# A change to a kernel

A Trainium2 kernel in raw Bass for eight cores. Each change is traced through the code before it is run; then its result is given, and at the end why.

## The inputs

From the reference program:

~~~python
D_MODEL = 1024
BATCH = 4
SEQ = 4096
DEPTH = 1
MEM_LEN = 256
POOL_WINDOWS = (2, 4, 8, 16)
POOL_GROUPS = 4
POOL_GROUP_DIM = D_MODEL // 8
POOL_WIDTH = POOL_GROUPS * POOL_GROUP_DIM
RET_HEADS = 4
RET_QK_DIM = D_MODEL // 8
RET_V_DIM = D_MODEL // 4
RET_QK_WIDTH = RET_HEADS * RET_QK_DIM
RET_V_WIDTH = RET_HEADS * RET_V_DIM
RET_CHUNK = 128
ROPE_BASE = 10000.0
XA_HEADS = 4
XA_HEAD_DIM = D_MODEL // 8
XA_WIDTH = XA_HEADS * XA_HEAD_DIM
N_BRANCHES = 3
IN_WIDTHS = (POOL_WIDTH, RET_QK_WIDTH, RET_QK_WIDTH, RET_V_WIDTH, RET_V_WIDTH, XA_WIDTH, N_BRANCHES * D_MODEL)
N_GROUPS = 4
EXPERTS_PER_GROUP = 8
TOP_K = 2
D_EXPERT = D_MODEL // 4
LN_EPS = 1e-5
ALPHA = (2.0 * DEPTH) ** 0.25
BETA = (8.0 * DEPTH) ** -0.25
kernel_name = 'hybrid_pool_retention_memory_hmoe'
~~~

The reference program's inputs, by name, type and shape, before any split over the cores:

~~~text
x: float32 [4, 4096, 1024]
mem: float32 [4, 256, 1024]
positions: int32 [4, 4096]
w_in: float32 [1, 1024, 7168]
w_pool_grp: float32 [1, 4, 128, 128]
pool_scale: float32 [1, 512]
ret_gn_w: float32 [1, 4, 256]
w_mem_kv: float32 [1, 1024, 1024]
w_br_pool: float32 [1, 512, 1024]
w_br_ret: float32 [1, 1024, 1024]
w_br_xa: float32 [1, 512, 1024]
w_out: float32 [1, 1024, 1024]
ln1_w: float32 [1, 1024]
ln1_b: float32 [1, 1024]
w_grp_router: float32 [1, 1024, 4]
b_grp_router: float32 [1, 4]
w_exp_router: float32 [1, 1024, 32]
b_exp_router: float32 [1, 32]
w_exp_gate: float32 [1, 4, 8, 1024, 256]
w_exp_up: float32 [1, 4, 8, 1024, 256]
w_exp_down: float32 [1, 4, 8, 256, 1024]
ln2_w: float32 [1, 1024]
ln2_b: float32 [1, 1024]
~~~

## The kernel

This version passes the check below. Parts that the changes do not touch are left out, as marked.

~~~python
from contextlib import ExitStack
import numpy as np
import concourse.bass as bass
import concourse.mybir as mybir
from concourse.bass_utils import run_bass_kernel_spmd
F32 = mybir.dt.float32
BF16 = mybir.dt.bfloat16
I32 = mybir.dt.int32
ALU = mybir.AluOpType
AF = mybir.ActivationFunctionType
AX = mybir.AxisListType
D = 1024
SEQ = 4096
T = 2048
NT = 16
# ... lines 16 to 21 left out
ALPHA = 2.0 ** 0.25
# ... lines 23 to 32 left out
def build_program():
# ... lines 34 to 36 left out
    x_own = din("x_own", [T, D])
# ... lines 38 to 65 left out
    with ExitStack() as es:
        def sb(name, shape, dt):
            return es.enter_context(nc.sbuf_tensor(name, list(shape), dt))
        def sem(name):
            return es.enter_context(nc.semaphore("s_" + name))
        A = sb("A", [128, 8, T], BF16)
        M = sb("M", [128, 8, T], BF16)
        ACC = sb("ACC", [128, NT, D], F32)
        RING = sb("RING", [128, NSLOT * 4096], BF16)
        ring = [RING[:, i * 4096:(i + 1) * 4096] for i in range(NSLOT)]
        UN = sb("UN", [128, 3072], F32)
        lnw = sb("lnw", [128, D], F32)
        lnb = sb("lnb", [128, D], F32)
# ... lines 79 to 116 left out
        S = h4(lnw[:])
        S_bf = [h4(lnb[:, i * 512:(i + 1) * 512].bitcast(BF16)) for i in range(2)]
        gnw = [x1Tlo[:].rearrange("p k c -> p (k c)").bitcast(F32), gates[:].rearrange("p t e -> p (t e)")[:, 0:512]]
        accb = ACC[:].rearrange("p t d -> p (t d)")
# ... lines 121 to 132 left out
        PB = [es.enter_context(nc.psum_tensor(f"pb{i}", [128, 1024], F32)) for i in range(4)]
        def bank(i):
            return PB[i // 2][:, (i % 2) * 512:(i % 2) * 512 + 512]
# ... lines 136 to 142 left out
        place_ap.append(UN[:, 0:2048].bitcast(BF16))
        tab_own = UN[:].rearrange("p (t c) -> p t c", t=NT)
# ... lines 145 to 148 left out
        wgrp_f = lnw[:, 0:512].rearrange("p (g d) -> p g d", g=4)
        wr32 = lnw[:, 512:800].rearrange("p (k n) -> p k n", k=8)
        wr_hif = lnb[:, 0:288].rearrange("p (k n) -> p k n", k=8)
# ... lines 152 to 162 left out
        exp_place = [RING[:, 6144:12288], RING[:, 18432:24576], Mb[:, 8192:14336], RING[:, 12288:18432], UN[:].bitcast(BF16), RING[:, 0:6144]]
# ... lines 164 to 213 left out
        s_ub, s_tail, s_ps, s_step, s_grp, s_yp, s_pool = sem("ub"), sem("tail"), sem("pooled"), sem("pstep"), sem("grp"), sem("yp"), sem("pool")
        s_mem, s_KmT, s_Vm, s_xqT, s_se, s_mx, s_ex = sem("mem"), sem("KmT"), sem("Vm"), sem("xqT"), sem("scores"), sem("max"), sem("exp_")
        s_rs, s_pn, s_pt, s_pT, s_pv, s_yx = sem("rs"), sem("pn"), sem("pt"), sem("pT"), sem("pv"), sem("yx")
        s_lnw, s_xo, s_x1d = sem("lnwb"), [sem(f"xo_yl{i}") for i in range(4)], [sem(f"x1d_out{i}") for i in range(4)]
        s_res, s_nmean, s_sq, s_s1, s_r1, s_nmr = sem("res"), sem("nmean"), sem("sq"), sem("s1"), sem("r1"), sem("nmr")
        s_nrm, s_lw, s_x1, s_hib, s_lob = sem("nrm"), sem("lw"), sem("x1"), sem("hib"), sem("lob")
# ... lines 220 to 225 left out
        s_yl = s_xo[0:3]
# ... lines 227 to 237 left out
        def act_table(e, which):
            e.wait_ge(s_tabd, 5 * which + 5)
            e.activation(out=tabs[1 - which][:, :, 0:128], in_=tmpA, func=AF.Sin, scale=float(-2.0 * np.pi)).then_inc(s_tab, 1)
            e.wait_ge(s_tab, 2 * which + 1)
            e.copy(out=tabs[1 - which][:, :, 128:192], in_=tabs[1 - which][:, :, 0:64]).then_inc(s_tab, 1)
        def dve_table(e, which, part):
# ... lines 244 to 248 left out
            if part == 1:
                e.tensor_scalar(out=tmpA[:, :, 64:128], in0=tmpA[:, :, 0:64], scalar1=0.25, scalar2=None, op0=ALU.add).then_inc(s_tabd, 1)
            elif part == 2:
                e.tensor_copy(out=tmpI, in_=tmpA).then_inc(s_tabd, 1)
            elif part == 3:
# ... lines 254 to 256 left out
        def dve_consts(e):
            e.memset(onesb[:], 1.0)
            e.memset(epsT[:, 0:1], LN_EPS)
            e.memset(epsA, LN_EPS / ALPHA ** 2)
# ... lines 261 to 335 left out
        def act_kd(e, t):
            e.wait_ge(s_kr, t + 1)
            for h in range(4):
                ins = e.activation(out=kd[:, t, h * 128:(h + 1) * 128], in_=pt12[t % 2][:, h, :], func=AF.Identity,
                                   scale=kdp[:, 4 * t + h:4 * t + h + 1])
# ... lines 341 to 363 left out
        def dve_prev_rot(e, t):
# ... lines 365 to 379 left out
            e.tensor_tensor(out=t12[:, :, 64:128], in0=pt34[:, :, 0:64], in1=pt34[:, :, 64:128], op=ALU.add).then_inc(s_kr, 1)
# ... lines 381 to 412 left out
        kqps, yps, vps = PB[0], h4(PB[1][:]), h4(PB[2][:])
# ... lines 414 to 420 left out
        def pe_two(e, t, pr, names, ready):
            for hf in range(2):
# ... lines 423 to 425 left out
                for k in range(8):
                    ins = e.matmul(PB[pr][:, hf * 512:(hf + 1) * 512], lhsT=xT[:, k, t * 128:(t + 1) * 128], rhs=wv[:, k, :],
# ... lines 428 to 485 left out
        def act_vd(e, t):
# ... lines 487 to 489 left out
            for h in range(4):
                ins = e.activation(out=vd[t % 2][:, h, :], in_=vps[:, h, :], func=AF.Identity, scale=kdec[:, h:h + 1])
            ins.then_inc(s_vd, 1)
        def act_yn(e, t):
# ... lines 494 to 496 left out
            for h in range(4):
                ins = e.activation(out=h4(yn)[:, h, :], in_=yps[:, h, :], func=AF.Identity, scale=rstd[:, h:h + 1], bias=nm[:, h:h + 1])
# ... lines 499 to 502 left out
        def act_own(e):
            act_S0(e)
            act_vd(e, 0)
            for t in range(NT):
# ... lines 507 to 519 left out
                e.activation(out=sg, in_=PB[0][:], func=AF.Silu).then_inc(s_sg, 1)
            act_Z(e, NT - 2)
            act_yn(e, NT - 1)
        def dve_rot(e, t):
            src = h8(PB[0][:])
# ... lines 525 to 540 left out
            e.tensor_tensor(out=qk[:, :, 64:128], in0=t34[:, :, 0:64], in1=t34[:, :, 64:128], op=ALU.add).then_inc(s_qkr, 1)
        def dve_norm(e, t):
# ... lines 543 to 553 left out
            e.tensor_tensor(out=ve, in0=mv[:, :, 1], in1=eps2, op=ALU.add).then_inc(s_nm, 1)
# ... lines 555 to 570 left out
        def dve_own(e):
# ... lines 572 to 574 left out
            for t in range(NT):
                if t > 0:
                    dve_norm(e, t - 1)
                if t + 1 < NT:
# ... lines 579 to 581 left out
                    for h in range(4):
                        ins = e.scalar_tensor_tensor(out=S[:, h, :], in0=S[:, h, :], scalar=GAMC[h], in1=vps[:, h, :], op0=ALU.mult, op1=ALU.add)
# ... lines 584 to 613 left out
        memT = UN[:, 0:1024].bitcast(BF16).rearrange("p (k m) -> p k m", k=8)
        KmT = UN[:, 1024:1536].bitcast(BF16).rearrange("p (h m) -> p h m", h=4)
        Vm = UN[:, 1536:2048].bitcast(BF16).rearrange("p (c n) -> p c n", c=2)
        sig1 = [UN[:, 2048 + i * 512:2560 + i * 512] for i in range(2)]
# ... lines 618 to 660 left out
        xqT = [h4(t_[:].bitcast(BF16)) for t_ in (lnw, lnb)]
        P = [h4(acc_f32(XA0, 1024)), h4(UN[:, 0:1024])]
        Pn = [acc_bf16(XA0 + 4096, 1024), UN[:, 2048:2560].bitcast(BF16)]
        pT = [acc_bf16(XA0 + 6144, 1024).rearrange("p (q s) -> p q s", q=8), UN[:, 2560:3072].bitcast(BF16).rearrange("p (q s) -> p q s", q=8)]
# ... lines 665 to 671 left out
        scps = h4(PB[1][:])
# ... lines 673 to 750 left out
        def pe_grp(e, i):
            e.wait_ge(s_ps, i + 1)
            if i > 0:
                e.wait_ge(s_yp, i)
# ... lines 755 to 782 left out
        def act_xq(e, n):
# ... lines 784 to 787 left out
            e.activation(out=xqT[g % 2][:, h, :], in_=bank(n % 2), func=AF.Copy, scale=XSC).then_inc(s_xqT, 1)
        def act_exp(e, i):
# ... lines 790 to 792 left out
            for h in range(4):
                ins = e.activation(out=P[i % 2][:, h, :], in_=scps[:, h, :], func=AF.Exp, bias=nmx[i % 2][:, h:h + 1], accum_out=sums[i % 2][:, h:h + 1])
# ... lines 795 to 800 left out
        def act_pool(e, i):
            gi, g = i // NG, i % NG
            e.wait_ge(s_u, i + 2)
            if i > 0:
                e.wait_ge(s_ps, i)
# ... lines 806 to 810 left out
        def act_tail(e, i):
            if i % NG < NG - 1:
                e.wait_ge(s_step, i + 1)
                e.wait_ge(s_ps, i + 1)
                e.copy(out=ub[0][:, 0:16], in_=ub[0][:, UW - 16:UW]).then_inc(s_tail, 1)
        def act_yp(e, i):
            gi, g = i // NG, i % NG
            e.wait_ge(s_grp, i + 1)
            e.activation(out=YP[:, gi, g * 512:(g + 1) * 512], in_=bank(7), func=AF.Identity, scale=pscale[:, gi:gi + 1]).then_inc(s_yp, 1)
# ... lines 820 to 865 left out
        def dve_pool(e, i):
            gi, g = i // NG, i % NG
            e.wait_ge(s_ub, i + 1)
            if i > 0:
                e.wait_ge(s_ps, i)
            cur = 0
            for s_ in range(gi + 1):
                sh = 1 << s_
                nxt = 1 if cur != 1 else 2
                ins = e.tensor_tensor(out=ub[nxt][:, sh:UW], in0=ub[cur][:, sh:UW], in1=ub[cur][:, 0:UW - sh], op=ALU.add)
# ... lines 876 to 878 left out
                cur = nxt
            ins.then_inc(s_step, 1)
            e.wait_ge(s_step, i + 1)
            if i > 0:
                e.wait_ge(s_grp, i)
            ins = e.scalar_tensor_tensor(out=pooled, in0=ub[cur][:, 16:UW], scalar=float(1.0 / WINS[gi]), in1=ub[0][:, 16:UW],
                                         op0=ALU.mult, op1=ALU.subtract)
            if g == 0:
                ins.then_inc(s_pool, 1)
                e.wait_ge(s_pool, own())
                e.tensor_tensor(out=ub[cur][:, 16:32], in0=ub[cur][:, 16:32], in1=invcnt[:, gi, :], op=ALU.mult).then_inc(s_pool, 1)
                e.wait_ge(s_pool, own())
                ins = e.tensor_tensor(out=pooled[:, 0:16], in0=ub[cur][:, 16:32], in1=ub[0][:, 16:32], op=ALU.subtract)
            ins.then_inc(s_ps, 1)
        def dve_xa(e):
            e.wait_ge(s_yn, NT)
            for i in range(18):
                if i < 16:
                    dve_max(e, i)
                if 1 <= i <= 16:
                    dve_pool(e, i - 1)
                if i < 16:
                    dve_rs(e, i)
                if i >= 2:
                    dve_pT(e, i - 2)
        sig = [acc_f32(XA0 + i * 2048, 512) for i in range(4)]
        tm = [acc_bf16(XA0 + 8192 + i * 1024, 512) for i in range(4)]
        def pe_gate02(e, n):
            it, br = n // 2, n % 2
            j, g = it // 4, it % 4
            gn = (("gt0a", "gt0b"), ("gt2a", "gt2b"))[br][it // 16]
            if it % 16 == 0:
                e.wait_ge(*landed(gn))
            if n >= 4:
                e.wait_ge(s_sig, n - 3)
            for k in range(8):
                ins = e.matmul(bank(n % 4), lhsT=w8(gn)[:, k, (j % 4) * 128:(j % 4) * 128 + 128], rhs=xT[:, k, g * 512:(g + 1) * 512],
                               start=(k == 0), stop=(k == 7))
            ins.then_inc(s_gt02, 1)
        def pe_merge02(e):
            e.wait_ge(s_yx, 16)
            e.wait_ge(s_yp, 16)
            e.wait_ge(*landed("wbp"))
            e.wait_ge(*landed("wbx"))
            for n in range(64):
                it, br = n // 2, n % 2
                j, g = it // 4, it % 4
                if n >= 4:
                    pe_gate02(e, n)
                    e.wait_ge(s_mm, n - 3)
                for k in range(4):
                    ins = e.matmul(bank(4 + n % 4), lhsT=w4(("wbp", "wbx")[br])[:, k, j * 128:(j + 1) * 128],
                                   rhs=(YP, YX)[br][:, k, g * 512:(g + 1) * 512], start=(k == 0), stop=(k == 3))
                ins.then_inc(s_br02, 1)
        def act_merge02(e):
            e.wait_ge(s_pn, 16)
            e.wait_ge(s_pt, 16)
            for n in range(64):
                e.wait_ge(s_gt02, n + 1)
                if n >= 4:
                    e.wait_ge(s_mm, n - 3)
                e.activation(out=sig[n % 4], in_=bank(n % 4), func=AF.Sigmoid).then_inc(s_sig, 1)
        def dve_merge02(e):
            e.wait_ge(s_yp, 16)
            e.wait_ge(s_ps, 16)
            for it in range(32):
                j, g = it // 4, it % 4
                cols = slice(g * 512, (g + 1) * 512)
                for br in range(2):
                    n = 2 * it + br
                    e.wait_ge(s_br02, n + 1)
                    e.wait_ge(s_sig, n + 1)
                    if it >= 2:
                        e.wait_ge((s_Ma, s_M)[br], it - 1)
                    e.tensor_tensor(out=tm[n % 4], in0=bank(4 + n % 4), in1=sig[n % 4], op=ALU.mult).then_inc(s_mm, 1)
                for br in range(2):
                    n = 2 * it + br
                    e.wait_ge(s_mm, n + 1)
                    if br == 1:
                        e.wait_ge(s_Ma, it + 1)
# ... lines 959 to 969 stand in the diff
        def logits(t):
            return bank(6 + t % 2)[:, 0:36]
# ... lines 972 to 994 stand in the diff
        def pe_out(e):
            e.wait_ge(*landed("wo0"))
            e.wait_ge(*landed("wo1"))
            e.wait_ge(s_mm, 64)
            e.wait_ge(s_M, 32)
            for s in range(NT + 4):
                if s < NT:
                    if s >= 2:
                        e.wait_ge(s_res, s - 1)
                    for hf in range(2):
                        for k in range(8):
                            ins = e.matmul(PB[s % 2][:, hf * 512:(hf + 1) * 512], lhsT=M[:, k, s * 128:(s + 1) * 128], rhs=wv_out[hf][:, k, :],
                                           start=(k == 0), stop=(k == 7))
                    ins.then_inc(s_ao, 1)
                t = s - 3
                if 0 <= t < NT:
                    e.wait_ge(s_hib, t + 1)
                    if t > 0:
                        e.wait_ge(s_x1T, t)
                    for k in range(8):
                        ins = e.transpose(out=tph[:, k, :], in_=hib[t % 4][:, k * 128:(k + 1) * 128], identity=identb[:])
                    ins.then_inc(s_tph, 1)
                    e.wait_ge(s_lob, t + 1)
                    if t > 0:
                        e.wait_ge(s_xlo, t)
                    for k in range(8):
                        ins = e.transpose(out=tpl[:, k, :], in_=lob[t % 2][:, k * 128:(k + 1) * 128], identity=identb[:])
                    ins.then_inc(s_tpl, 1)
                t = s - 4
                if t >= 0:
                    e.wait_ge(s_x1T, t + 1)
                    e.wait_ge(s_xlo, t + 1)
                    if t >= 2:
                        e.wait_ge(s_gate, t - 1)
                    for k in range(8):
                        e.matmul(logits(t), lhsT=x1T[t % 2][:, k, :], rhs=wr_hi[:, k, :], start=(k == 0), stop=False)
                        e.matmul(logits(t), lhsT=x1Tl[t % 2][:, k, :], rhs=wr_hi[:, k, :], start=False, stop=False)
                        ins = e.matmul(logits(t), lhsT=x1T[t % 2][:, k, :], rhs=wr_lo[:, k, :], start=False, stop=(k == 7))
                    ins.then_inc(s_rt, 1)
        def act_out(e):
            for s in range(NT + 3):
# ... lines 1036 to 1042 stand in the diff
                if t >= 0:
                    e.wait_ge(s_tph, t + 1)
                    if t >= 2:
                        e.wait_ge(s_rt, t - 1)
# ... lines 1047 to 1053 stand in the diff
                    if t >= 4:
                        e.wait_ge(s_tph, t - 3)
                        e.wait_ge(s_lob, t - 3)
                        e.wait_ge(s_x1d[t % 4], 16 * (t // 4))
                    e.copy(out=hib[t % 4], in_=ACC[:, t, :]).then_inc(s_hib, 1)
        def dve_out(e):
            for s in range(NT + 5):
                if s < NT:
# ... lines 1062 to 1068 stand in the diff
                t = s - 1
                if 0 <= t < NT:
# ... lines 1071 to 1077 stand in the diff
                    if t >= 2:
                        e.wait_ge(s_rt, t - 1)
                    e.tensor_copy(out=x1Tl[t % 2], in_=tpl).then_inc(s_xlo, 1)
                t = s - 5
                if t >= 0:
                    e.wait_ge(s_rt, t + 1)
                    e.tensor_tensor(out=gates[:, t, :], in0=logits(t), in1=br32[:], op=ALU.add).then_inc(s_gate, 1)
                if s < NT:
                    e.wait_ge(s_s1, s + 1)
                    e.reciprocal(out=r1, in_=s1).then_inc(s_r1, 1)
                    e.wait_ge(s_r1, s + 1)
                    e.tensor_scalar(out=nmr, in0=nmean, scalar1=r1, scalar2=None, op0=ALU.mult).then_inc(s_nmr, 1)
# ... lines 1090 to 1096 stand in the diff
                if t >= 2:
                    e.wait_ge(s_tpl, t - 1)
                e.tensor_tensor(out=lob[t % 2], in0=ACC[:, t, :], in1=hib[t % 4], op=ALU.subtract).then_inc(s_lob, 1)
        un = lambda o, n: UN[:, o:o + n]
        g3 = lambda o, n: un(o, NT * n).rearrange("p (t e) -> p t e", t=NT)
        bc3 = lambda a, n: a.unsqueeze(2).broadcast_to([128, NT, n])
        row3 = lambda a, n: a.unsqueeze(1).broadcast_to([128, NT, n])
        gmax, gsum, pgrp, gidx, m1, m2, i1, i2, e2 = [un(i * 16, 16) for i in range(9)]
        Lgs, oh, ge, tg = [g3(144 + i * 64, 4) for i in range(4)]
        sel, sel2, eq1, eq2, mk1, mk2 = [g3(400 + i * 128, 8) for i in range(6)]
        cntf, nbf, pfa, pfb, exf, Dv = [un(1168 + i * 32, 32) for i in range(6)]
        cnti = un(1360, 32).bitcast(I32)
        ecmp = un(1392, NDYN * 32).rearrange("p (j e) -> p j e", j=NDYN)
        edyn = un(2384, NDYN)
        pos, posi_, coli, ri, colf, rf = [un(2416 + i * 32, 32) for i in range(6)]
        posi_, coli, ri = [a_.bitcast(I32) for a_ in (posi_, coli, ri)]
        lst, ldd, ldst = [un(2608 + i * 64, NCOL) for i in range(3)]
        w1 = wk[:, 0:16]
        w2 = wk[:, 16:32]
        MK = m_bf16(0, 1024).rearrange("p (k t e) -> p k t e", k=2, t=NT)
        MM = m_bf16(2048, 512).rearrange("p (t e) -> p t e", t=NT)
        ga = m_f32(4096, 512).rearrange("p (t e) -> p t e", t=NT)
        gb = m_f32(6144, 512).rearrange("p (t e) -> p t e", t=NT)
        POS = m_f32(8192, 512).rearrange("p (t e) -> p t e", t=NT)
        PSEL = m_f32(10240, 1024).rearrange("p (k t e) -> p k t e", k=2, t=NT)
        E4M = m_f32(14336, 512)
        OR = m_bf16(16384, 32 * 128).rearrange("p (j r) -> p j r", j=32)
        OC = Ab[:, 8192:8192 + 32 * 2 * NCOL].rearrange("p (j c) -> p j c", j=32)
        NXG = 8
        XG = [Ab[:, i * 1024:(i + 1) * 1024] for i in range(NXG)]
        XGT = [Ab[:, 8192 + i * 1024:8192 + (i + 1) * 1024].rearrange("p (k s) -> p k s", k=8) for i in range(2)]
        sa = [Ab[:, 10240 + i * 512:10240 + (i + 1) * 512].bitcast(F32) for i in range(2)]
        hb = [Ab[:, 11264 + i * 256:11264 + (i + 1) * 256] for i in range(2)]
        hT = [Ab[:, 11776 + i * 256:11776 + (i + 1) * 256].rearrange("p (c s) -> p c s", c=2) for i in range(2)]
        yb = [m_f32(i * 4096, 1024) for i in range(4)] + [Ab[:, 12288 + i * 2048:12288 + (i + 1) * 2048].bitcast(F32) for i in range(2)]
        E4 = gates[:, :, 4:36].rearrange("p t (g e) -> p t g e", g=4)
        E4Mg = E4M.rearrange("p (t g e) -> p t g e", t=NT, g=4)
        E4Me = E4M.rearrange("p (t g e) -> p t e g", t=NT, g=4)
        io4 = row3(i4m, 4)
        io8 = row3(i8m, 8)
        rkps = bank(0)
        rk3 = rkps.rearrange("p (t e) -> p t e", t=NT)
        cps = bank(1)[:, 0:32]
        lps = bank(2)[:, 0:2 * NCOL]
        n_sort, n_cols = [0], []
        def step():
            n_sort[0] += 1
            return n_sort[0]
        def dve_sort(e):
            e.wait_ge(s_gate, NT)
            e.tensor_reduce(out=gmax, in_=Lg, axis=AX.X, op=ALU.max).then_inc(s_sort, 1)
            e.wait_ge(s_sort, step())
            e.tensor_tensor(out=Lgs, in0=Lg, in1=bc3(gmax, 4), op=ALU.subtract).then_inc(s_sort, 1)
            e.wait_ge(s_sort, step())
            e.scalar_tensor_tensor(out=tg, in0=Lgs, scalar=0.0, in1=io4, op0=ALU.is_equal, op1=ALU.mult).then_inc(s_sort, 1)
            e.wait_ge(s_sort, step())
            e.tensor_reduce(out=gidx, in_=tg, axis=AX.X, op=ALU.min).then_inc(s_sort, 1)
            e.wait_ge(s_sort, step())
            e.tensor_tensor(out=oh, in0=io4, in1=bc3(gidx, 4), op=ALU.is_equal).then_inc(s_sort, 1)
            e.wait_ge(s_sort, step())
            e.tensor_tensor(out=E4Mg, in0=E4, in1=oh.unsqueeze(3).broadcast_to([128, NT, 4, 8]), op=ALU.mult).then_inc(s_sort, 1)
            e.wait_ge(s_sort, step())
            e.tensor_reduce(out=sel, in_=E4Me, axis=AX.X, op=ALU.add).then_inc(s_sort, 1)
            e.wait_ge(s_sort, step())
            for src, m, eq, ii, mk in ((sel, m1, eq1, i1, mk1), (sel2, m2, eq2, i2, mk2)):
                if src is sel2:
                    e.scalar_tensor_tensor(out=sel2, in0=mk1, scalar=-1.0e30, in1=sel, op0=ALU.mult, op1=ALU.add).then_inc(s_sort, 1)
                    e.wait_ge(s_sort, step())
                e.tensor_reduce(out=m, in_=src, axis=AX.X, op=ALU.max).then_inc(s_sort, 1)
                e.wait_ge(s_sort, step())
                e.tensor_tensor(out=eq, in0=src, in1=bc3(m, 8), op=ALU.is_equal).then_inc(s_sort, 1)
                e.wait_ge(s_sort, step())
                e.tensor_tensor(out=eq, in0=eq, in1=io8, op=ALU.mult).then_inc(s_sort, 1)
                e.wait_ge(s_sort, step())
                e.tensor_reduce(out=ii, in_=eq, axis=AX.X, op=ALU.min).then_inc(s_sort, 1)
                e.wait_ge(s_sort, step())
                e.tensor_tensor(out=mk, in0=io8, in1=bc3(ii, 8), op=ALU.is_equal).then_inc(s_sort, 1)
                e.wait_ge(s_sort, step())
            ohb = oh.unsqueeze(3).broadcast_to([128, NT, 4, 8])
            for k, mk in ((0, mk1), (1, mk2)):
# ... lines 1177 to 1180 left out
            e.tensor_tensor(out=MM, in0=MK[:, 0], in1=MK[:, 1], op=ALU.add).then_inc(s_mk, 1)
            e.wait_ge(s_cnt, 1)
            e.tensor_scalar(out=cntf, in0=cps, scalar1=-128.0, scalar2=0.0, op0=ALU.add, op1=ALU.max).then_inc(s_sort, 1)
            e.wait_ge(s_sort, step())
            e.tensor_scalar(out=cnti, in0=cntf, scalar1=127.0, scalar2=None, op0=ALU.add).then_inc(s_sort, 1)
# ... lines 1186 to 1191 left out
            for i, sh in enumerate((1, 2, 4, 8, 16)):
                nxt = (pfa, pfb)[i % 2]
                e.tensor_copy(out=nxt[:, 0:sh], in_=cur[:, 0:sh])
                e.tensor_tensor(out=nxt[:, sh:32], in0=cur[:, sh:32], in1=cur[:, 0:32 - sh], op=ALU.add).then_inc(s_sort, 1)
# ... lines 1196 to 1200 left out
            e.scalar_tensor_tensor(out=Dv, in0=exf, scalar=128.0, in1=dbase, op0=ALU.mult, op1=ALU.add).then_inc(s_sort, 1)
# ... lines 1202 to 1204 left out
            e.tensor_tensor(out=gb, in0=rk3, in1=row3(e128, 32), op=ALU.add).then_inc(s_sort, 1)
            e.wait_ge(s_sort, step())
            e.tensor_tensor(out=POS, in0=ga, in1=gb, op=ALU.add).then_inc(s_sort, 1)
# ... lines 1208 to 1212 left out
            e.tensor_reduce(out=pos.rearrange("p (k t) -> p k t", k=2), in_=PSEL, axis=AX.X, op=ALU.add).then_inc(s_sort, 1)
# ... lines 1214 to 1235 left out
            e.scalar_tensor_tensor(out=ldst, in0=lps[:, NCOL:2 * NCOL], scalar=128.0, in1=ldd, op0=ALU.mult, op1=ALU.add).then_inc(s_sort, 1)
            e.wait_ge(s_sort, step())
            e.scalar_tensor_tensor(out=iyt[:], in0=lst, scalar=-1.0, in1=ldst, op0=ALU.add, op1=ALU.add).then_inc(s_sort, 1)
# ... lines 1239 to 1243 left out
            e.tensor_reduce(out=edyn, in_=ecmp, axis=AX.X, op=ALU.add).then_inc(s_sort, 1)
            e.wait_ge(s_sort, step())
            e.scalar_tensor_tensor(out=idw[:], in0=edyn, scalar=128.0, in1=pcol0.broadcast_to([128, NDYN]), op0=ALU.mult, op1=ALU.add).then_inc(s_idx, 1)
            e.wait_ge(s_exp, 1)
            e.tensor_reduce(out=gsum, in_=ge, axis=AX.X, op=ALU.add).then_inc(s_sort, 1)
# ... lines 1249 to 1252 left out
            e.tensor_scalar(out=w2, in0=e2, scalar1=1.0, scalar2=None, op0=ALU.add).then_inc(s_sort, 1)
# ... lines 1254 to 1256 left out
            e.scalar_tensor_tensor(out=w1, in0=w1, scalar=1.0 / ALPHA, in1=pgrp, op0=ALU.mult, op1=ALU.mult).then_inc(s_sort, 1)
# ... lines 1258 to 1342 left out
        def pe_down(e, u):
# ... lines 1344 to 1348 left out
            for hf in range(2):
                for fc in range(2):
                    ins = e.matmul(PB[1 + u % 2][:, hf * 512:(hf + 1) * 512], lhsT=hT[u % 2][:, fc, :],
# ... lines 1352 to 1364 left out
        def act_moe(e):
            for u in range(NU + 2):
# ... lines 1367 to 1378 left out
                if v >= 0:
# ... lines 1380 to 1382 left out
                    e.copy(out=yb[v % NYB][:, 0:512], in_=PB[1 + v % 2][:, 0:512]).then_inc(s_yA, 1)
# ... lines 1384 to 1390 left out
        def dve_moe(e):
            dve_xgt(e, 0)
            dve_xgt(e, 1)
            for u in range(NU + 2):
# ... lines 1395 to 1401 left out
                if v >= 0:
# ... lines 1403 to 1405 left out
                    e.tensor_copy(out=yb[v % NYB][:, 512:1024], in_=PB[1 + v % 2][:, 512:1024]).then_inc(s_yD, 1)
# ... lines 1407 to 1435 left out
        def act_final(e):
            for t in range(NT):
                sm, nmean, ss, sd, r_ = f_sm(t)
                e.wait_ge(s_fd, t + 1)
                e.activation(out=sqf, in_=ACC[:, t, :], func=AF.Square, bias=nmean, accum_out=ss).then_inc(s_fact, 1)
                e.wait_ge(s_fact, 2 * t + 1)
                e.activation(out=sd, in_=ss, func=AF.Sqrt, scale=1.0 / D, bias=epsA).then_inc(s_fact, 1)
        def dve_final(e):
            e.wait_ge(s_idx, 3)
            e.wait_ge(s_lnw, 64)
            for i in range(NT + 1):
                if i < NT:
                    a = ACC[:, i, :]
                    sm, nmean, ss, sd, r_ = f_sm(i)
                    e.wait_ge(s_yl[i % 3], 32 * (i // 3 + 1) + 64)
                    e.scalar_tensor_tensor(out=a, in0=YL[(i % 3) * 2], scalar=w1[:, i:i + 1], in1=a, op0=ALU.mult, op1=ALU.add).then_inc(s_fa, 1)
                    e.wait_ge(s_fa, 2 * i + 1)
                    e.scalar_tensor_tensor(out=a, in0=YL[(i % 3) * 2 + 1], scalar=w2[:, i:i + 1], in1=a, op0=ALU.mult, op1=ALU.add,
                                           accum_out=sm).then_inc(s_fa, 1)
                    e.wait_ge(s_fa, 2 * i + 2)
                    e.tensor_scalar(out=nmean, in0=sm, scalar1=-1.0 / D, scalar2=None, op0=ALU.mult).then_inc(s_fd, 1)
                if i > 0:
                    t = i - 1
                    o = ob[t % 4]
                    sm, nmean, ss, sd, r_ = f_sm(t)
# ... lines 1461 to 1463 left out
                    e.scalar_tensor_tensor(out=o, in0=ACC[:, t, :], scalar=nmean, in1=lnw[:], op0=ALU.add, op1=ALU.mult).then_inc(s_fw, 1)
# ... lines 1465 to 1467 left out
                    e.scalar_tensor_tensor(out=o, in0=o, scalar=r_, in1=lnb[:], op0=ALU.mult, op1=ALU.add).then_inc(s_fb, 1)
# ... lines 1469 to 1571 left out
        def sp_prog(e):
# ... lines 1573 to 1577 left out
            e.wait_ge(s_x1, NT)
            e.dma_start(out=lnw[:], in_=ln2_w.partition_broadcast(128)).then_inc(s_lnw, 16)
            e.dma_start(out=lnb[:], in_=ln2_b.partition_broadcast(128)).then_inc(s_lnw, 16)
# ... lines 1581 to 1664 left out
def kernel(x, mem, positions, w_in, w_pool_grp, pool_scale, ret_gn_w, w_mem_kv, w_br_pool, w_br_ret,
# ... lines 1666 to 1695 left out
    for c in range(8):
# ... lines 1697 to 1700 left out
        m["x_own"] = np.ascontiguousarray(x[b, hf * T:(hf + 1) * T])
# ... lines 1702 to 1714 left out
~~~

## The check

Each version is built for the chip and then run in the instruction-level simulator with its race detector on. The run must end, and the outputs must be finite and agree with the reference within bounds. A version can fail by a data race, a semaphore race, a deadlock, NaN or inf, wrong values, a read of memory that it has not written, or a refusal by the build. The simulator fills memory that was never written with NaN and refuses most reads of bytes that still belong to an earlier tile. The race detector takes semaphore waits and drains, with what follows from them, as order. Queue order serves between TensorE's matmuls and transposes, except in the row-tile case below; on another engine it does not order a compute instruction's write after an earlier compute instruction's read, whatever the distance. It also counts as data races, when nothing orders them, two engines on one PSUM bank and 32-partition quadrant, reads included; two matmuls from different row tiles of one tiling mode into one bank and quadrant; and two Pool instructions in which different Q7 cores both read or both write the same 16 partitions, the cores being counted from each operand's start partition. A wait on an engine's compute instruction covers its earlier compute instructions. Most reads of SBUF or PSUM bytes last written under another tensor's name are refused, padding included.

## Change 1, to the kernel above

~~~diff
--- before.py
+++ after.py
@@ -959,11 +959,11 @@
                     e.tensor_tensor(out=M[:, j, cols], in0=M[:, j, cols], in1=tm[n % 4], op=ALU.add).then_inc((s_Ma, s_M)[br], 1)
         wv_out = [w8("wo0"), w8("wo1")]
         xo = [Ab[:, i * 2048:(i + 1) * 2048].bitcast(F32) for i in range(4)]
+        xo_first = [ACC[:, NT - 1, :], UN[:, 2048:3072]]
         hib = [Ab[:, 8192 + i * 1024:8192 + (i + 1) * 1024] for i in range(4)]
         lob = [Ab[:, 12288 + i * 1024:12288 + (i + 1) * 1024] for i in range(2)]
         x1T = [Ab[:, 14336 + i * 1024:15360 + i * 1024].rearrange("p (k c) -> p k c", k=8) for i in range(2)]
         x1Tl = [x1Tlo[:], UN[:, 2560:3072].bitcast(BF16).rearrange("p (k c) -> p k c", k=8)]
-        sqo = UN[:, 2048:2560].bitcast(BF16)
         tph = bank_bf(4).rearrange("p (k c) -> p k c", k=8)
         tpl = bank_bf(5).rearrange("p (k c) -> p k c", k=8)
         Lg = gates[:, :, 0:4]
@@ -972,23 +972,29 @@
         def ln_small(t):
             o = 80 + t % 2 * 20
             return [small[:, o + i:o + i + 1] for i in range(6)]
+        def xo_of(t):
+            return xo_first[t] if t < 2 else xo[t % 4]
         def sp_xo(e, t):
-            if t >= 4:
+            if t >= 6:
                 e.wait_ge(s_x1, t - 3)
-            e.dma_start(out=xo[t % 4], in_=x_own[t * 128:(t + 1) * 128, :]).then_inc(s_xo[t % 4], 16)
+            e.dma_start(out=xo_of(t), in_=x_own[t * 128:(t + 1) * 128, :]).then_inc(s_xo[t % 4], 16)
         def sp_out(e):
             e.wait_ge(s_yx, 16)
             e.wait_ge(s_se, 16)
             e.dma_start(out=lnw[:], in_=ln1_w.partition_broadcast(128)).then_inc(s_lnw, 16)
             e.dma_start(out=lnb[:], in_=ln1_b.partition_broadcast(128)).then_inc(s_lnw, 16)
+            e.wait_ge(s_yp, 16)
+            e.wait_ge(s_ps, 16)
+            for t in range(2):
+                sp_xo(e, t)
             e.wait_ge(s_gt02, 64)
-            for t in range(4):
+            for t in range(2, 6):
                 sp_xo(e, t)
             e.wait_ge(s_br02, 64)
             for u in (0, 1, 3):
                 sp_expert(e, u)
             for t in range(NT):
-                if t + 4 < NT:
+                if 6 <= t + 4 < NT:
                     sp_xo(e, t + 4)
                 e.wait_ge(s_hib, t + 1)
                 e.dma_start(out=x1d[t * 128:(t + 1) * 128, :], in_=hib[t % 4]).then_inc(s_x1d[t % 4], 16)
@@ -1036,7 +1042,7 @@
                 if s < NT:
                     sm, nmean, ss, s1, r1, nmr = ln_small(s)
                     e.wait_ge(s_nmean, s + 1)
-                    e.activation(out=sqo, in_=xo[s % 4], func=AF.Square, bias=nmean, accum_out=ss).then_inc(s_sq, 1)
+                    e.activation(out=ACC[:, s, :], in_=xo_of(s), func=AF.Square, bias=nmean, accum_out=ss).then_inc(s_sq, 1)
                     e.wait_ge(s_sq, s + 1)
                     e.activation(out=s1, in_=ss, func=AF.Sqrt, scale=1.0 / D, bias=epsT[:, 0:1]).then_inc(s_s1, 1)
                 t = s - 3
@@ -1047,7 +1053,7 @@
                     e.copy(out=x1T[t % 2], in_=tph).then_inc(s_x1T, 1)
                 if s < NT:
                     e.wait_ge(s_nmr, s + 1)
-                    e.activation(out=xo[s % 4], in_=xo[s % 4], func=AF.Identity, scale=r1, bias=nmr).then_inc(s_nrm, 1)
+                    e.activation(out=xo_of(s), in_=xo_of(s), func=AF.Identity, scale=r1, bias=nmr).then_inc(s_nrm, 1)
                 t = s - 1
                 if 0 <= t < NT:
                     e.wait_ge(s_x1, t + 1)
@@ -1062,7 +1068,7 @@
                     sm, nmean, ss, s1, r1, nmr = ln_small(s)
                     e.wait_ge(s_ao, s + 1)
                     e.wait_ge(s_xo[s % 4], 16 * (s // 4 + 1))
-                    e.scalar_tensor_tensor(out=xo[s % 4], in0=xo[s % 4], scalar=ALPHA, in1=PB[s % 2][:], op0=ALU.mult, op1=ALU.add,
+                    e.scalar_tensor_tensor(out=xo_of(s), in0=xo_of(s), scalar=ALPHA, in1=PB[s % 2][:], op0=ALU.mult, op1=ALU.add,
                                            accum_out=sm).then_inc(s_res, 1)
                     e.wait_ge(s_res, s + 1)
                     e.tensor_scalar(out=nmean, in0=sm, scalar1=-1.0 / D, scalar2=None, op0=ALU.mult).then_inc(s_nmean, 1)
@@ -1071,7 +1077,7 @@
                     e.wait_ge(s_nrm, t + 1)
                     if t == 0:
                         e.wait_ge(s_lnw, 32)
-                    e.tensor_tensor(out=xo[t % 4], in0=xo[t % 4], in1=lnw[:], op=ALU.mult).then_inc(s_lw, 1)
+                    e.tensor_tensor(out=xo_of(t), in0=xo_of(t), in1=lnw[:], op=ALU.mult).then_inc(s_lw, 1)
                 t = s - 3
                 if 0 <= t < NT:
                     e.wait_ge(s_tpl, t + 1)
@@ -1090,7 +1096,7 @@
                 t = s - 1
                 if 0 <= t < NT:
                     e.wait_ge(s_lw, t + 1)
-                    e.tensor_tensor(out=ACC[:, t, :], in0=xo[t % 4], in1=lnb[:], op=ALU.add).then_inc(s_x1, 1)
+                    e.tensor_tensor(out=ACC[:, t, :], in0=xo_of(t), in1=lnb[:], op=ALU.add).then_inc(s_x1, 1)
         def pool_out(e):
             for t in range(NT):
                 e.wait_ge(s_hib, t + 1)
~~~

### Trace

1. The diff, hunk by hunk.
 - Views: `xo_first = [ACC[:, NT - 1, :], UN[:, 2048:3072]]` is added and `sqo` (UN 2048:2560, bf16) is removed. `x1Tl[1]` stays at UN 2560:3072.
 - `xo_of(t)` picks `xo_first` for t = 0, 1 and `xo[t % 4]` otherwise. `sp_xo` now waits on `s_x1` only from t = 6, and still increments `s_xo[t % 4]`.
 - `sp_out`: tiles 0 and 1 are loaded after `s_yp` 16 and `s_ps` 16, tiles 2 to 5 after `s_gt02` 64, and the loop loads from tile 6.
 - `act_out`: the Square's full output goes to `ACC[:, s, :]` in fp32, and its input is `xo_of(s)`. The normalisation runs in place on `xo_of(s)`.
 - `dve_out`: the residual, the multiply by `lnw` and the add of `lnb` use `xo_of`.

2. Load indices. Issues are t = 0, 1; then 2, 3, 4, 5; then in the loop `if 6 <= t + 4 < NT` gives 6 at loop t = 2 up to 15 at loop t = 11. Every tile is loaded once. The slots of `xo` are: t=2 slot 2, t=3 slot 3, t=4 slot 0, t=5 slot 1, t=6 slot 2. Tile 6 waits `s_x1` ≥ 3, which is the add of tile 2, the last read of slot 2. Tile 8 waits `s_x1` ≥ 5, so tile 4 has left slot 0. Tile 15 waits 12, so tile 11 has left slot 3. Slot reuse closes on `e.wait_ge(s_x1, t - 3)`.

3. Is the new Square destination free at s = 0? `ACC[:, 0, :]` may alias operands of the merge. ACT waits `s_nmean` ≥ 1. That is incremented by DVE after its wait on `s_ao` ≥ 1, and PE increments `s_ao` after its own branch matmuls and `e.wait_ge(s_mm, 64)`, `e.wait_ge(s_M, 32)`. DVE's own reads of `sig` and `tm` come earlier than its `s_nmean` instruction. So PE and DVE uses of the merge are ordered before the write, on every s.

4. Does the Square's write collide with the later x1 write to the same tile? DVE writes `ACC[:, t, :]` after `s_lw` ≥ t+1, and the `s_lw` multiply waits `s_nrm` ≥ t+1. ACT's normalisation follows the Square and waits on `s_nmr`. So the write order Square, then x1, closes on `e.wait_ge(s_nrm, t + 1)`. The ACT engine may write fp32 to SBUF, and `ACC` is fp32.

5. `ACC[:, 15, :]` as tile 0's buffer. Its last use as tile 0 is DVE's add at s = 1, which increments `s_x1` to 1. The next writer is ACT's Square at s = 15. ACT waits `s_x1` ≥ 1 at s = 1, before its hib copy of tile 0, so read precedes write. At s = 0 the Square reads ACC tile 15 and writes ACC tile 0, with no overlap.

6. Is ACC tile 15 free when the load is issued, before the merge ends? It is bytes 61440 to 65536 of a partition. `sig` spans XA0 to XA0+8192 and `tm` XA0+8192 to XA0+12288, by the byte offsets in their definitions. The value of XA0 and the places of `ub`, `pooled`, `YP` and `YX` are left out. With XA0 = 49152 the merge scratch would end exactly at 61440, but that is not printed. If `ub` and `pooled` lie there, `s_ps` 16 covers DVE's reads and `s_yp` 16 covers PE's reads of `pooled`, since ACT waits `s_grp` ≥ 16 first. This part stays open, without evidence of a fault.

7. UN 2048:3072 as tile 1's buffer. The latest earlier tenants are `Pn[1]` and `pT[1]`. SP waits `s_yx` ≥ 16 first; the left-out lines hold the chain from `s_pt` and `s_pv` to it, but the names put the last use of both before YX. Later tenant: `x1Tl[1]` at UN 2560:3072, first written by DVE for t = 1 at s = 4. Queue order on DVE does not order that write after the read at s = 2, so a semaphore path is needed. DVE waits `s_tpl` ≥ 2; PE waited `s_lob` ≥ 2; the `lob` subtraction stands in `pool_out` after its `s_hib` wait; ACT waited `s_x1` ≥ 2 before that hib. `s_x1` = 2 is the add that reads tile 1. The path closes.

8. Semaphore counts of the loads. Increments of 16 per DMA:
 - `s_xo[0]`: tiles 0, 4, 8, 12; `s_xo[1]`: tiles 1, 5, 9, 13.
 - DVE waits `e.wait_ge(s_xo[s % 4], 16 * (s // 4 + 1))`: 16 at s = 0, 32 at s = 4.
 - The total of each is 64, which agrees with the `+ 64` in `dve_final`.

9. How many DMAs are in flight on one of these semaphores? In the earlier code tile 4 waited `s_x1` ≥ 1, so DVE had already passed its wait for tile 0 before tile 4's DMA was issued. Now `if t >= 6:` skips that wait for tiles 4 and 5. SP's path is: issue tiles 0 and 1, wait `s_gt02` ≥ 64, issue 2, 3, 4, 5. Does anything between order tile 0's completion before tile 4's issue? `s_gt02` is incremented by PE's gate matmuls, which read `xT` and weights, not `xo_first[0]`. No wait on `s_xo[0]` stands on SP, PE or ACT in the printed path. DVE's first wait on it is in `dve_out` at s = 0, after `s_ao` ≥ 1, and nothing makes SP wait for that.

10. Consequence. Tiles 0 and 4 can both be in flight on `s_xo[0]`, and tiles 1 and 5 on `s_xo[1]`. The Trainium skill, on its DMA page, says that a DMA's 16 increments come from engines that finish independently, that completion is not FIFO per issuing engine, and that two in-flight DMAs sharing one semaphore can let the lower wait pass before the earlier data has landed. So `s_xo[0]` ≥ 16 at s = 0 can be met by tile 4's increments, with `ACC[:, 15, :]` not yet filled. The long time between tile 0's issue and tile 4's makes the values likely right, but elapsed time is not an order that semaphores establish.

11. Could the queue order on SP close it? The same page says data descriptors of a later DMA may finish first, and that only the completion semaphore orders DMAs. It does not close. The `s_x1d` semaphores show the contrasting pattern: ACT waits `16 * (t // 4)` before refilling the hib slot, so each semaphore has one DMA in flight.

12. Deadlock check. The added SP waits on `s_yp` and `s_ps` need PE, ACT and DVE pooling work; `pe_merge02` itself waits `s_yp` 16 before its gates run on, so SP's new waits precede `s_gt02` 64 anyway. No cycle appears in the printed lines.

13. Weighing. Memory reuse closes where lines are printed, with ACC tile 15's earlier tenants unseen. The missing order between tile 0's wait and tile 4's increments, and likewise tiles 1 and 5, holds on every schedule since no path exists. The forecast is a semaphore race on `s_xo[0]`, first met at the `s_xo` wait for s = 0; an unordered read of the same buffer is the secondary form.

Verdict before the run: it fails with a semaphore race (chance of passing: 9 in 100).

### Result

The version failed with a semaphore race.

~~~text
SemaphoreRace: DVE (I-10933) waits for semaphore $204 s_xo_yl0 >= 16, which can be met by SP (I-13115) (incremented it to 16) and also by SP (I-13120) (incremented it to 32): on hardware the wait may pass after either.
~~~

## Trying a fix

Steps 9 and 10 found this. DVE (I-10933) waits for `s_xo_yl0` >= 16; SP's I-13115 is likely tile 0's load and I-13120 tile 4's. Tiles 1 and 5 share the slip. Tiles 4 and 5 must be issued after their predecessors' counts, keeping the early loads.

~~~diff
--- before.py
+++ after.py
@@ -976,4 +976,6 @@
             return xo_first[t] if t < 2 else xo[t % 4]
         def sp_xo(e, t):
+            if 4 <= t < 6:
+                e.wait_ge(s_xo[t % 4], 16)
             if t >= 6:
                 e.wait_ge(s_x1, t - 3)
~~~

SP now issues tiles 4 and 5 only after all 16 increments of tiles 0 and 1, so the later increments come after those that DVE's waits count. Totals stay 64, and the new waits need only loads already issued, so no deadlock arises. Later loads follow `s_x1`, past DVE's earlier load waits. The remaining risk is a data race on the early destination `ACC[:, NT - 1, :]`, whose earlier tenants rest on the unprinted XA0; this seems less likely than a pass. Chance of passing: 87 in 100.

The patched version passed the check.

The pass confirms that SP's two waits on `s_xo` order the increments of tiles 4 and 5 after those of tiles 0 and 1; the patched version was not run on a chip. The patch cures the fault and keeps the early loads. It gives up any overlap of tile 0's transfer with tile 4's, and of tile 1's with tile 5's. The two waits were not tested separately. The doubt about `ACC[:, NT - 1, :]` brought no failure.

## Why change 1 failed

The Trainium skill's DMA page gives the deciding rule: with two DMAs in flight on one semaphore, the later one's engine completions can fill the earlier one's count. Before the change, `if t >= 4: e.wait_ge(s_x1, t - 3)` made tile 4 wait for tile 0's add, which follows DVE's wait on tile 0. A chip would be exposed to a stale read of `ACC[:, NT - 1, :]`, though the time between the two loads probably hides it; this was not run.

The trace in hindsight. The forecast was right, and steps 9 and 10, which decided it, hold. The "unordered read of the same buffer" in step 13 follows from the same missing order and is not a separate fault. Step 6 rested on left-out lines (the value of XA0 and the places of `ub`, `pooled`, `YP` and `YX`), and step 7 took part of the Pn and pT chain from names. The patched version keeps both early loads and passed, so in the simulator those doubts are settled for the tenants of ACC tile 15 and UN 2048:3072.

To carry over. When a change issues DMA loads earlier and relaxes a buffer-reuse wait, check whether that wait also kept two DMAs on one semaphore from being in flight together before the first one's count was waited for.
